# A change to a kernel

A Trainium2 kernel in raw Bass. Each change is traced through the code before it is run; then its result is given, and at the end why.

## The inputs

From the reference program:

~~~python
D_MODEL = 1024
BATCH = 1
SEQ = 512
DEPTH = 2
HEAD_DIM = 64
H_A = 8
KV_RANK = 128
H_IDX = 8
D_IDX = 64
TOPK_MAX = 256
H_B = 8
Q_BLOCK = 128
N_BUCKETS = 32
T5_MAX_DIST = 128
G_C = 8
CHUNK = 128
C_WIDTH = G_C * HEAD_DIM
G_D = 8
D_WIDTH = G_D * HEAD_DIM
CONV_W = 3
D_FF = 2816
N_EVEN = (DEPTH + 1) // 2
N_ODD = DEPTH // 2
ALPHA = (2.0 * DEPTH) ** 0.25
BETA = (8.0 * DEPTH) ** -0.25
LN_EPS = 1e-5
EVEN_WIDTHS = (H_A * HEAD_DIM, KV_RANK, H_IDX * D_IDX, D_IDX, H_IDX,
               H_B * HEAD_DIM, H_B * HEAD_DIM, H_B * HEAD_DIM, H_B)
ODD_WIDTHS = (C_WIDTH, C_WIDTH, D_WIDTH, D_WIDTH, D_WIDTH)
EVEN_PROJ = sum(EVEN_WIDTHS)
ODD_PROJ = sum(ODD_WIDTHS)
EVEN_MIX = H_A * HEAD_DIM + H_B * HEAD_DIM
ODD_MIX = C_WIDTH + D_WIDTH
DEPTH_2 = 1
CTX_LEN = 256
GRID_W = 64
ATT_HEADS = 8
ATT_KV_HEADS = 2
ATT_GROUP = ATT_HEADS // ATT_KV_HEADS
ATT_HEAD_DIM = 64
ATT_WIDTH = ATT_HEADS * ATT_HEAD_DIM
ATT_KV_WIDTH = ATT_KV_HEADS * ATT_HEAD_DIM
ROPE_THETA = 10000.0
def setup_inputs(seed=0):
    out = dict(first_inputs(seed))
    for name, value in second_inputs(seed + 1).items():
        if name != "x":
            out[name + "_2"] = value
    return out
def setup_inputs(seed=0):
    import zlib
    import numpy as np
    out = dict(_drawn_inputs(seed))
    spreads = {}
    factors = {'rel_bias': 3.224,
     'od_sgu_g': 8.0,
     'od_sgu_b': 3.558,
     'ctx_2': 6.271,
     'c_ctx_2': 2.825,
     'b_mod_2': 2.71,
     'g_norm1_2': 8.0,
     'g_q_2': 8.0,
     'g_k_2': 8.0,
     'lb_raw_2': 8.0,
     'g_hg_2': 8.0,
     'g_norm2_2': 8.0,
     'g_final_2': 2.732}
    for name, (base, spread) in spreads.items():
        noise = np.random.default_rng([zlib.crc32(name.encode()), seed]).standard_normal(out[name].shape)
        drawn = base * np.exp(spread * noise) if base else spread * noise
        out[name] = __import__('jax').numpy.asarray(drawn.astype(out[name].dtype))
    for name, factor in factors.items():
        out[name] = (out[name] * factor).astype(out[name].dtype)
    return out
~~~

## The kernel

This version passes the check below. Parts that the changes do not touch are left out, as marked.

~~~python
import math
from contextlib import ExitStack
import concourse.bass as bass
import numpy as np
from concourse import mybir
F32 = mybir.dt.float32
F32R = mybir.dt.float32r
U8 = mybir.dt.uint8
ALU = mybir.AluOpType
ACT = mybir.ActivationFunctionType
AX = mybir.AxisListType
P = 128
# ... lines 13 to 16 left out
LC = 256
HEADS, HD = 8, 64
# ... lines 19 to 36 left out
SB_Q, SB_HQ, SB_HG, SB_K, SB_V, SB_I, SB_FF, SB_FB, SB_N = 0, 4, 8, 12, 13, 14, 18, 22, 26
SB_CTX = SB_K
# ... lines 39 to 42 left out
        self.dram, self.n, self.kt, self.cols = dram, dram.shape[0], kt, kt * P
        self.before, self.next = before, None
# ... lines 45 to 50 left out
        self.sem, self.n = sem, 0
# ... lines 52 to 55 left out
def build(nc, A, out):
    with ExitStack() as ctx:
        def sem(name):
            return ctx.enter_context(nc.semaphore(name))
        place = {"at": (nc.sbuf_base + 31) // 32 * 32}
# ... lines 61 to 79 left out
        ident = keep("ident", [P, P])
        mean_of = keep("mean_of", [P, P])
        cols = keep("cols", [P, A["cols"].shape[1]])
# ... lines 83 to 85 left out
        ARENA = place["at"]
        psum = ctx.enter_context(nc.psum_tensor("psum", [P, 8 * T], F32))
        bank = [psum[:, b * T:(b + 1) * T] for b in range(8)]
        signals = ([sem(f"w_loaded{s}") for s in range(RAW)], sem("w_high"), sem("w_low"), sem("w_used"))
        W, before = {}, None
# ... lines 91 to 247 left out
        far, at = sb("far_bias", [P, HEADS], at=at)
# ... lines 249 to 431 left out
        def rows(h):
            return slice((h % 2) * HD, (h % 2) * HD + HD)
        def blk(i):
            return slice(i * P, (i + 1) * P)
        with nc.Block() as block:
# ... lines 437 to 484 left out
            def _(act):
# ... lines 486 to 501 left out
                def prob_out(i, k):
                    u = unit(i, k)
                    if k < HEADS:
                        dst = pTb[:, k % 2, 0:i + 1, :]
                        if i or k >= 2:
                            act.wait_ge(a["pv_b"], HEADS * i + k - 1)
                    else:
                        dst = pTa[:, 0:i + 1, k % 4, :]
# ... lines 510 to 549 left out
            def _(dve):
# ... lines 551 to 647 left out
                for n, (scale, v, g) in enumerate(((8, 0, "g1"), (32, 0, "g2"), (8, 1, "g1"))):
                    g0 = A["place"][g]
                    nc.vector.scalar_tensor_tensor(gmod[:, n, :], modT[:, scale:scale + KD, v], 1.0, cols[:, g0:g0 + KD],
                                                   ALU.add, ALU.mult).then_inc(a["mod_evac"], 1)
            @block.tensor
            def _(pe):
                for n, t in enumerate((EV_CKV, EV_VB, EV_VB + 1, EV_VB + 2, EV_VB + 3, EV_MISC)):
# ... lines 655 to 658 left out
                    mm.then_inc(a["turned"], 1)
# ... lines 660 to 688 left out
                def turn(i, k):
                    u = unit(i, k)
                    pe.wait_ge(a["norm"], u + 1)
                    if u >= 2:
                        pe.wait_ge(a["prob_out"], u - 1)
                    else:
                        pe.wait_ge(a["turned_out"], 6)
                    for j in range(i + 1):
                        mm = nc.tensor.transpose(bank[3 + u % 2][:, blk(j)], tl[:, u % RING, blk(j)], ident[:, :])
                    mm.then_inc(a["prob_t"], 1)
# ... lines 699 to 755 left out
        sq, at_s = sb("sq", [P, 2, T], at=scratch)
        rstd, at_s = sb("rstd", [P, T], at=at_s)
# ... lines 758 to 762 left out
        s_zsum = sem("z_summed")
        s_out = [sem(f"stored{s}") for s in range(3)]
        nm = {n: sem("norm_" + n) for n in ("off", "sq", "zsq", "mean", "mean_sq", "var", "xc", "sum", "rstd", "y", "affine", "high")}
        count = dict.fromkeys([*nm, "zsum", "tap", "conv", "silu", "hid", "hid_hi", "hid_lo", "warm"], 0)
        ff = {n: sem("ffn_" + n) for n in ("tap", "conv", "silu", "hid", "hid_hi", "hid_lo")}
        def load_table(function):
            n, e = take("warm", 1), A["place"]["eps"]
            nc.scalar.activation(warm[:, n:n + 1], cols[:, e:e + 1], function)
# ... lines 771 to 774 left out
        class Residual(Stage):
# ... lines 776 to 800 left out
            def after_chunk(self, pe, j):
                if j == 0:
                    self.under.tensor(pe)
                if j == 2 and self.gate is None:
                    pe.wait_ge(acc_free[0], self.f0[0] + 2)
                    nc.tensor.matmul(bank[6][:, :], mean_of[:, :], xT[:, 0, :], start=True, stop=True).then_inc(nm["mean"], 1)
# ... lines 807 to 814 left out
            def square(self, act, i, r):
# ... lines 816 to 819 left out
                nc.scalar.activation(tile_sq[:, r % 2, :], xT[:, i * nt + r, :], ACT.Square).then_inc(nm["sq"], 1)
# ... lines 821 to 832 left out
            def vector(self, dve):
# ... lines 834 to 841 left out
                def take_off(i, r):
                    t = i * nt + r
                    x, b = xT[:, t, :], r % 2
                    dve.wait_ge(nm["mean"], self.c["mean"] + 1)
                    dve.wait_ge(acc_free[b], i * (nt // 2) + (self.f0[b] + r // 2 + 2))
                    nc.vector.scalar_tensor_tensor(x, bank[6][:, :], -float(KD), x, ALU.mult, ALU.add).then_inc(nm["off"], 1)
                    dve.wait_ge(nm["off"], i * nt + (self.c["off"] + r + 1))
                    dve.wait_ge(s_zsum, i * nt + (self.c["zsum"] + r + 1))
                    nc.vector.tensor_tensor(zsum[:, :], zsum[:, :], x, ALU.add).then_inc(s_zsum, 1)
                def add_square(i, r):
                    dve.wait_ge(nm["sq"], i * nt + (self.c["sq"] + r + 1))
                    dve.wait_ge(nm["zsq"], i * nt + (self.c["zsq"] + r + 1))
                    nc.vector.tensor_tensor(zsq[:, :], zsq[:, :], tile_sq[:, r % 2, :], ALU.add).then_inc(nm["zsq"], 1)
# ... lines 855 to 883 left out
        def keep_clock(pe, number):
            for _ in range(number):
                nc.tensor.matmul(bank[5][:, 0:P], mean_of[:, :], ident[:, :], start=True, stop=True)
        class Norm(Part):
# ... lines 888 to 900 left out
            def tensor(self, pe):
                if self.kind == "ln":
                    keep_clock(pe, 14)
                    pe.wait_ge(s_zsum, self.zsum)
                    nc.tensor.matmul(bank[6][:, :], mean_of[:, :], zsum[:, :], start=True, stop=True).then_inc(nm["mean"], 1)
                if self.c["rstd"]:
                    pe.wait_ge(nm["rstd"], self.c["rstd"])
# ... lines 908 to 915 left out
                for t in range(KD):
                    pe.wait_ge(nm["sq"], self.at("sq", t))
                    nc.tensor.matmul(bank[7][:, 0:self.n], mean_of[:, :], sq[:, t % 2, 0:self.n],
                                     start=t == 0, stop=t == KD - 1).then_inc(nm["sum"], 1)
            def scalar(self, act):
                load_table(ACT.Ln)
                if self.source:
                    for t in range(KD):
# ... lines 924 to 926 left out
                        nc.scalar.activation(sq[:, t % 2, 0:self.n], self.x[:, t, :], ACT.Square).then_inc(nm["sq"], 1)
                e, r = A["place"]["eps"] + self.eps, rstd[:, 0:self.n]
                if self.kind == "ln":
                    act.wait_ge(nm["mean"], self.at("mean", 0))
# ... lines 931 to 936 left out
                nc.scalar.activation(r, var, ACT.Ln, bias=cols[:, e:e + 1]).then_inc(nm["rstd"], 1)
                act.wait_ge(nm["rstd"], self.at("rstd", 0))
                nc.scalar.activation(r, r, ACT.Exp, scale=-0.5).then_inc(nm["rstd"], 1)
                if self.right:
                    for t in range(KD):
                        act.wait_ge(nm["y"], self.at("y", t))
                        nc.scalar.activation(self.right[0][:, t, :], yt[:, t % 3, 0:self.n], ACT.Identity, bias=self.shift(t),
                                             scale=self.gain(t)).then_inc(nm["high"], 1)
            def centre(self, dve, t):
                if self.kind == "ln" and t < KD:
                    nc.vector.tensor_tensor(self.x[:, t, :], self.x[:, t, :], bank[6][:, :], ALU.subtract).then_inc(nm["xc"], 1)
            def vector(self, dve):
                early = 5
                if self.kind == "ln":
                    dve.wait_ge(nm["mean_sq"], self.at("mean_sq", 0))
                    dve.wait_ge(nm["sum"], self.summed())
                    nc.vector.tensor_tensor(rstd[:, :], bank[7][:, :], rstd[:, :], ALU.subtract).then_inc(nm["var"], 1)
                    for t in range(early):
                        self.centre(dve, t)
                dve.wait_ge(nm["rstd"], self.at("rstd", 1))
                for t in range(KD + 1):
# ... lines 958 to 967 left out
                    if t and self.right:
# ... lines 969 to 972 left out
                        nc.vector.tensor_tensor(self.right[1][:, v, :], full, self.right[0][:, v, :].bitcast(F32),
                                                ALU.subtract).then_inc(self.ready[0], 1)
            def gpsimd(self, pool):
                for t in range(KD):
                    pool.wait_ge(nm["y"], self.at("y", t))
                    dst = self.x[:, t, :] if self.kind == "ln" else ht[:, t % 3, 0:self.n]
# ... lines 979 to 987 left out
        class Up(Stage):
# ... lines 989 to 999 left out
            def scalar(self, act):
                load_table(ACT.Silu)
                self.first_high(act)
                def tile(i, j, ahead):
# ... lines 1004 to 1016 left out
                    if j % 2:
# ... lines 1018 to 1021 left out
                        nc.scalar.activation(hidH[:, i * 2 + j // 2, :], hid[:, :], ACT.Copy).then_inc(ff["hid_hi"], 1)
                chunks(act, self.w.n, tile)
            def vector(self, dve):
                self.first_low(dve)
                def tile(i, j, ahead):
                    b = j % 2
                    if self.taps is not None:
                        acc, y = bank[b], ab[:, b, :]
                        dve.wait_ge(ff["tap"], i * RAW + (self.c["tap"] + j + 1))
                        nc.vector.scalar_tensor_tensor(y[:, 1:T], acc[:, 0:T - 1], self.tap(i, j, 1), y[:, 1:T],
                                                       ALU.mult, ALU.add).then_inc(ff["conv"], 1)
# ... lines 1033 to 1092 left out
        c_ready, s_ctx = sem("c_ready"), sem("ctx_in")
        class ContextNorm(Norm):
# ... lines 1095 to 1097 left out
            def sync(self, sp):
                sp.dma_start(cT[:, :, :], A["cT"]).then_inc(s_ctx, 16)
# ... lines 1100 to 1108 left out
        o = {n: sem("odd_" + n) for n in ("par", "tril", "turned", "own", "square", "rstd", "gz", "tap", "mix", "full", "high")}
# ... lines 1110 to 1113 left out
        class OddMixer(Project):
# ... lines 1115 to 1120 left out
            def sync(self, sp):
                sp.wait_ge(self.w.used, self.w.c0)
                sp.dma_start(sgu_w[:, :, :], A["sgu_w"]).then_inc(o["par"], 16)
                sp.dma_start(sgu_b[:, :, :], A["sgu_b"]).then_inc(o["par"], 16)
                sp.dma_start(sgu_g[:, :], A["sgu_g"]).then_inc(o["par"], 16)
# ... lines 1126 to 1134 left out
            def tensor(self, pe):
# ... lines 1136 to 1139 left out
                for m in range(4):
# ... lines 1141 to 1143 left out
                    mm.then_inc(o["turned"], 1)
# ... lines 1145 to 1159 left out
            def scalar(self, act):
# ... lines 1161 to 1169 left out
                def high(t):
                    act.wait_ge(o["full"], 5 + t if t < 4 else t - 3)
                    nc.scalar.activation(xH[:, t, :], od_hT[:, self.result_tile(t), :], ACT.Copy).then_inc(o["high"], 1)
                for c in range(OD_N - 1):
# ... lines 1174 to 1179 left out
                    if c == 9:
                        act.wait_ge(o["own"], 8)
                        nc.scalar.activation(vst[:, 2, :], vst[:, 1, :], ACT.Ln, bias=cols[:, e:e + 1], scale=1.0 / HD)\
                            .then_inc(o["rstd"], 1)
                        act.wait_ge(o["rstd"], 1)
                        nc.scalar.activation(vst[:, 2, :], vst[:, 2, :], ACT.Exp, scale=-0.5).then_inc(o["rstd"], 1)
# ... lines 1186 to 1198 left out
            def vector(self, dve):
# ... lines 1200 to 1206 left out
                def values_in():
                    for m in range(4):
                        dve.wait_ge(o["turned"], m + 1)
# ... lines 1210 to 1212 left out
                    wait(step(nc.vector.tensor_reduce(vst[:, 0, :], groups(vtm), AX.X, ALU.add)))
# ... lines 1214 to 1219 left out
                def normalise():
                    dve.wait_ge(o["rstd"], 2)
                    wait(7)
                    nc.vector.tensor_tensor(groups(vtm), groups(vtm), per_group(2), ALU.mult).then_inc(o["own"], 1)
                    own.n += 1
                    wait(own.n)
                    dve.wait_ge(o["par"], 48)
                    assert step(nc.vector.tensor_tensor(vtm[:, :, :], vtm[:, :, :],
                                                        sgu_g[:, :].unsqueeze(1).to_broadcast([P, NB, HEADS * HD]), ALU.mult)) == self.normed
# ... lines 1229 to 1287 left out
        sb_hT, at = sb("sb_hT", [P, SB_N, T], at=ARENA)
        sb_hc, at = sb("sb_hc", [P, SB_N - SB_CTX, LC], at=at)
# ... lines 1290 to 1298 left out
        NK = LC + T
        KT = NK // P
        pT2, _ = sb("probs_t", [P, KT, 4, P], at=at)
        rope, at = sb("rope", [P, 4, T], at=at)
        nrot, at = sb("head_rot", [P, 2, T], at=at)
        nsin, at = sb("head_sin", [P, 2, T], at=at)
        turn64, at = sb("rope_turn", [P, P], at=at)
        mean64, at = sb("mean_of_head", [P, P], at=at)
        sec_par = sem("sec_par")
        class ProjectBoth(Stage):
            def sync(self, sp):
                super().sync(sp)
                for tile, dram in ((mean64, "mean64"), (turn64, "turn64"), (rope, "rope")):
                    sp.dma_start(tile[...], A[dram]).then_inc(sec_par, 16)
                sp.wait_ge(sec_par, 48)
            def tensor(self, pe):
                w = self.w
                def tile(i, j):
# ... lines 1317 to 1319 left out
                    products(pe, w, j, (cH, cL), bank[2 + j % 2][:, 0:LC]).then_inc(w.used, 1)
                self.first_chunks(pe)
                tiles(pe, SB_CTX, lambda i, j: self.chunk(pe, i, j), RAW)
                tiles(pe, w.n, tile, SB_CTX)
            def scalar(self, act):
                self.first_high(act)
                def tile(i, j, ahead, both):
                    self.finished(act, i, j)
                    if both:
                        nc.scalar.activation(sb_hc[:, i * RAW + (j - SB_CTX), :], bank[2 + j % 2][:, 0:LC], ACT.Copy)
                    self.emptied(nc.scalar.activation(sb_hT[:, i * RAW + j, :], bank[j % 2][:, :], ACT.Copy), j)
                    self.high(act, i, j, ahead)
                with act.Fori(0, SB_CTX // RAW) as i:
                    for j in range(RAW):
                        tile(i, j, True, False)
                chunks(act, self.w.n, lambda i, j, ahead: tile(i, j, ahead, True), SB_CTX)
# ... lines 1336 to 1341 left out
        kall, at = sb("keys", [P, NK], at=at)
        qst = [xH[:, 4:8, :], xL[:, 4:8, :]]
        kst, at = sb("keys_split", [P, 2, 2, NK], F32R, at=at)
        vall, at = sb("values", [P, KT, P], at=at)
        st2, at = sb("stat2", [P, 3, 32], at=at)
        nrs, _ = sb("head_rstd", [P, 6, T], at=raw_at)
        pr2, at2 = sb("probs2", [P, 4, NK], at=split_at)
        nsq, at2 = sb("head_sq", [P, 2, T], at=at2)
# ... lines 1350 to 1356 stand in the diff
        NR = NT - 1
        GATES_AT = 8
        SUMS_AT = 14
        g = {n: sem("gla_" + n) for n in (
            "lb", "inside", "sig", "fg", "k", "ln", "scan", "diff", "exp",
            "mult", "level", "pred", "since", "to_end", "qe", "kd", "kd_turned", "kd_out", "kv", "state", "ksum", "diag",
            "diag_out", "o", "sq", "mean", "rstd", "y")}
        shared = {n: b[n] for n in ("v_turned", "v_out", "o_hi", "o_lo")}
        VT, OT = 2, NB
        CTX_FF = SB_FF - SB_CTX
        def gate(u):
            return (u % 2) * HG + u // 2
        def bx(u):
            return sb_hT[:, SB_FF + gate(u), :]
        def bc(u):
            return sb_hc[:, CTX_FF + gate(u), :]
        def both(tile, d):
            return tile[:, d * HG:(d + 1) * HG, :]
        gates_x, gates_c = sb_hT[:, SB_FF:SB_FF + U7, :], sb_hc[:, CTX_FF:CTX_FF + U7, :]
        lb = Steps(g["lb"])
        def lb_step(dve, ins):
            dve.wait_ge(g["lb"], lb.mark(ins))
        def lower_bounds(dve):
            r = A["place"]["lb_raw"]
            raw0, raw1 = cols[:, r:r + U7], cols[:, r + U7:r + 2 * U7]
            lb_step(dve, nc.vector.tensor_tensor(lbs[:, 0, :], raw0, raw1, ALU.max))
# ... lines 1383 to 1389 stand in the diff
            lb_step(dve, nc.vector.tensor_scalar(lbs[:, 5, :], lbs[:, 0, :], -1.0, 1.0, ALU.mult, ALU.add))
            lb_step(dve, nc.vector.tensor_scalar(lbs[:, 0, :], lbs[:, 0, :], GATE_FLOOR, None, ALU.max))
            e = A["place"]["g_hg"]
            lb_step(dve, nc.vector.tensor_scalar(gain_hg[:, :], cols[:, e:e + 1], float(P) ** -0.5, None, ALU.mult))
        LB_STEPS = 9
        def sum_gates(dve, u):
            dve.wait_ge(g["ln"], 4)
            x, c = (bx(u), bc(u)) if u % 2 == 0 else (bx(u)[:, ::-1], bc(u)[:, ::-1])
            nc.vector.tensor_tensor_scan(x, inside[:, :], x, 0.0, ALU.mult, ALU.add).then_inc(g["scan"], 1)
            nc.vector.tensor_tensor_scan(c, c, c, 0.0, ALU.add, ALU.bypass).then_inc(g["scan"], 1)
        def head_tile(n):
            return sb_hT[:, SB_K, :] if n == 0 else sb_hc[:, SB_K - SB_CTX, :] if n == 1 else sb_hT[:, SB_Q + n - 2, :]
        def width(n):
            return LC if n == 1 else T
        def turned(v):
# ... lines 1405 to 1433 stand in the diff
        def turns(u):
            return 3 * (u // 2) + (1 if u % 2 == 0 else 3)
        def out_low(dve, i):
            dve.wait_ge(b["o_hi"], i + 1)
            nc.vector.tensor_tensor(xL[:, 0:4, blk(i)], bank[7][:, :].rearrange("p (r q) -> p r q", r=4),
                                    xH[:, 0:4, blk(i)].bitcast(F32), ALU.subtract).then_inc(b["o_lo"], 1)
        U2 = 8 * NB
        with nc.Block() as block:
# ... lines 1442 to 1448 stand in the diff
                pool.wait_ge(g["inside"], 1)
# ... lines 1450 to 1463 stand in the diff
                        for f in (bx(u), bc(u)):
                            nc.gpsimd.tensor_scalar(f, f, lbs[:, 5, t:t + 1], lbs[:, 0, t:t + 1], ALU.mult, ALU.add)\
                                .then_inc(g["fg"], 1)
                        pool.wait_ge(g["fg"], 2 * t + 2)
                        nc.gpsimd.tensor_scalar(kx[:, u, :], bx(u), -1.0, 1.0, ALU.mult, ALU.add).then_inc(g["k"], 1)
                        nc.gpsimd.tensor_scalar(kc[:, u, :], bc(u), -1.0, 1.0, ALU.mult, ALU.add).then_inc(g["k"], 1)
            @block.scalar
            def _(act):
                e = A["place"]["eps"] + 1
                for n in range(NT):
# ... lines 1474 to 1480 stand in the diff
                for n in range(NT):
                    act.wait_ge(b["rstd"], n + 1)
                    r = nrs[:, n, 0:width(n)]
# ... lines 1484 to 1494 stand in the diff
                        for t in (both(gates_x, d), both(gates_c, d)):
                            nc.scalar.activation(t, t, ACT.Ln).then_inc(g["ln"], 1)
                def prob_out(u):
                    r = u % 4
                    if u % 2 == 0 and u >= 4:
                        act.wait_ge(b["pv"], u // 2 - 1)
                    if u % 2:
                        act.wait_ge(b["prob_t"], turns(u) - 1)
                        src = bank[5][:, :].rearrange("s (r j q) -> s j r q", r=2, j=2)
                        nc.scalar.activation(pT2[:, 4:KT, r - 1:r + 1, :], src, ACT.Copy).then_inc(b["prob_out"], 1)
                    act.wait_ge(b["prob_t"], turns(u))
                    nc.scalar.activation(pT2[:, 0:4, r, :], bank[4 + u % 2 * 2][:, :].rearrange("s (j q) -> s j q", j=4),
                                         ACT.Copy).then_inc(b["prob_out"], 1)
                for u in range(U2 + HIGH + 1):
                    if OUT <= u < U2 + OUT:
                        prob_out(u - OUT)
# ... lines 1511 to 1517 stand in the diff
                            act.wait_ge(b["prob_t"], turns(u - 4))
                        nc.scalar.activation(pr2[:, u % 4, :], wide[:, logit_cols(u)], ACT.Exp, bias=st2[:, 0, u:u + 1],
                                             accum_out=st2[:, 1, u:u + 1]).then_inc(b["exp"], 1)
                    if u == U2 + OUT:
                        x = sb_hT[:, SB_HQ:SB_HG + HG, :]
                        nc.scalar.activation(x, x, ACT.Silu)
                    if u >= HIGH and (u - HIGH) % 8 == 7:
                        i = (u - HIGH) // 8
                        act.wait_ge(b["pv"], 4 * i + 4)
                        nc.scalar.activation(xH[:, 0:4, blk(i)], bank[7][:, :].rearrange("p (r q) -> p r q", r=4), ACT.Copy)\
                            .then_inc(b["o_hi"], 1)
# ... lines 1529 to 1563 stand in the diff
                        dve.wait_ge(b["exp"], v + 1)
                        nc.vector.reciprocal(st2[:, 2, v:v + 1], st2[:, 1, v:v + 1]).then_inc(b["recip"], 1)
                    if u < U2:
                        dve.wait_ge(b["logits"], u + 1)
                        nc.vector.tensor_reduce(st2[:, 0, u:u + 1], wide[:, logit_cols(u)], AX.X, ALU.max, negate=True)\
                            .then_inc(b["max"], 1)
                    if 0 <= v < U2:
                        dve.wait_ge(b["recip"], v + 1)
# ... lines 1572 to 1580 stand in the diff
                    if SUMS_AT <= u < SUMS_AT + U7:
                        sum_gates(dve, u - SUMS_AT)
                    if u >= HIGH + 1 and (u - HIGH - 1) % 8 == 7:
# ... lines 1584 to 1616 stand in the diff
                        nc.tensor.matmul(wide[:, c0 + c:c0 + c + k.stop - k.start], q, kst[:, kv, 0, k], start=True, stop=False)
                        mm = nc.tensor.matmul(wide[:, c0 + c:c0 + c + k.stop - k.start], q, kst[:, kv, 1, k], start=False, stop=True)
                    mm.then_inc(b["logits"], 1)
                def turn(u):
                    pe.wait_ge(b["norm"], u + 1)
                    if u >= 2:
                        pe.wait_ge(b["prob_out"], turns(u - u % 2 - 1))
                    for j in range(4, KT):
                        mm = nc.tensor.transpose(bank[5][:, blk(2 * (u % 2) + j - 4)], pr2[:, u % 4, blk(j)], ident[:, :])
                    if u % 2:
                        mm.then_inc(b["prob_t"], 1)
                    for j in range(4):
                        mm = nc.tensor.transpose(bank[4 + u % 2 * 2][:, blk(j)], pr2[:, u % 4, blk(j)], ident[:, :])
                    mm.then_inc(b["prob_t"], 1)
                def values(n):
                    kv, half = (n // 2) % 2, n % 2
# ... lines 1633 to 1635 left out
                    for j in range(KT):
                        mm = nc.tensor.matmul(bank[7][rows(kv), half * 2 * P:(half + 1) * 2 * P], vall[:, j, kv * HD:(kv + 1) * HD],
                                              pT2[:, j, 2 * half:2 * half + 2, :], start=j == 0, stop=j == KT - 1)
                    mm.then_inc(b["pv"], 1)
                for u in range(U2 + HIGH):
                    if u < U2:
                        logits(u)
                    if TURN <= u < U2 + TURN:
                        turn(u - TURN)
# ... lines 1645 to 1655 left out
        eb = sb_hT[:, SB_Q:SB_Q + 2, :]
        kds = (sb_hT[:, SB_Q + 2:SB_Q + 4, :].rearrange("p a t -> p (a t)")[:, 0:5 * P],
               sb_hT[:, SB_K:SB_K + 2, :].rearrange("p a t -> p (a t)")[:, 0:5 * P])
# ... lines 1659 to 1677 left out
        with nc.Block() as block:
# ... lines 1679 to 1687 left out
            def _(pool):
# ... lines 1689 to 1695 left out
                def sum_keys(hd):
                    if hd:
                        pool.wait_ge(g["diag"], hd)
                    else:
                        pool.wait_ge(shared["v_out"], VT + 2 * HG)
                    nc.gpsimd.tensor_tensor(ksum, kx[:, 2 * hd, :], kx[:, 2 * hd + 1, :], ALU.add).then_inc(g["ksum"], 1)
# ... lines 1702 to 1712 left out
                    nc.gpsimd.tensor_tensor(mk, halves(kx[:, u, :], u, l)[1], ek, ALU.mult).then_inc(g["mult"], 1)
# ... lines 1714 to 1718 left out
            def _(act):
# ... lines 1720 to 1733 left out
                def kd_out(u):
                    act.wait_ge(g["kd_turned"], u + 1)
                    if u:
                        act.wait_ge(g["kv"], u)
# ... lines 1738 to 1740 left out
                def read_out(hd, part):
                    if part == 0:
                        act.wait_ge(g["o"], hd + 1)
                        nc.scalar.activation(osq, bank[6][:, :], ACT.Square, scale=HG_SCALE).then_inc(g["sq"], 1)
                    elif part == 1:
                        act.wait_ge(g["mean"], hd + 1)
# ... lines 1747 to 1749 left out
                        nc.scalar.activation(ors, bank[7][:, :], ACT.Ln, bias=cols[:, e:e + 1]).then_inc(g["rstd"], 1)
                        act.wait_ge(g["rstd"], 2 * hd + 1)
                        nc.scalar.activation(ors, ors, ACT.Exp, scale=-0.5).then_inc(g["rstd"], 1)
                    else:
                        act.wait_ge(g["y"], 2 * hd + 2)
                        nc.scalar.activation(xH[:, 4 + hd, :], oy, ACT.Copy).then_inc(shared["o_hi"], 1)
                prepare(0)
                for hd in range(HG):
                    act.wait_ge(shared["v_turned"], VT + 2 * hd + 2)
                    nc.scalar.activation(v_tm7[:, hd, 0:NB, :], bank[3][:, :].rearrange("t (c v) -> t c v", c=NB), ACT.Copy)\
                        .then_inc(shared["v_out"], 1)
                    nc.scalar.activation(v_tm7[:, hd, NB:NB + 2, :], bank[4][:, 0:LC].rearrange("t (c v) -> t c v", c=2), ACT.Copy)\
                        .then_inc(shared["v_out"], 1)
# ... lines 1763 to 1783 left out
            def _(dve):
                def states(u):
                    dve.wait_ge(g["kv"], u + 1)
# ... lines 1787 to 1789 left out
                    nc.vector.tensor_tensor(qe[:, u % 4, :], sb_hT[:, SB_HQ + u // 2, :], eb[:, u % 2, :], ALU.mult).then_inc(g["qe"], 1)
                    S = state[:, u % 4, :, :]
                    nc.vector.tensor_copy(S[:, 0, :], bank[5][:, 0:P]).then_inc(g["state"], 1)
                    for p in range(3):
                        dve.wait_ge(g["state"], 4 * u + p + 1)
                        nc.vector.scalar_tensor_tensor(S[:, p + 1, :], S[:, p, :], eb[:, u % 2, last(u, chunk_at(u, p))],
                                                       bank[5][:, blk(p + 1)], ALU.mult, ALU.add).then_inc(g["state"], 1)
                def read_out(hd, part):
                    if part == 0:
                        dve.wait_ge(g["rstd"], 2 * hd + 2)
# ... lines 1800 to 1803 left out
                        nc.vector.tensor_tensor(oy, oy, sb_hT[:, SB_HG + hd, :], ALU.mult).then_inc(g["y"], 1)
# ... lines 1805 to 1817 left out
                for n in range(JOBS + LAG):
                    if n < JOBS:
# ... lines 1820 to 1826 left out
                        nc.vector.tensor_tensor(dk, border, k, ALU.subtract).then_inc(g["diff"], 1)
# ... lines 1828 to 1836 left out
            def _(pe):
                for hd in range(HG):
                    if hd:
                        pe.wait_ge(shared["v_out"], VT + 2 * hd)
                    for c in range(NB):
                        mm = nc.tensor.transpose(bank[3][:, blk(c)], sb_hT[:, SB_I + hd, blk(c)], ident[:, :])
                    mm.then_inc(shared["v_turned"], 1)
                    for c in range(2):
                        mm = nc.tensor.transpose(bank[4][:, blk(c)], sb_hc[:, SB_I - SB_CTX + hd, blk(c)], ident[:, :])
                    mm.then_inc(shared["v_turned"], 1)
                pe.wait_ge(shared["v_out"], VT + 2 * HG)
                def turn(u):
                    pe.wait_ge(g["kd"], u + 1)
                    if u:
                        pe.wait_ge(g["kd_out"], u)
                    for p in range(3):
                        nc.tensor.transpose(bank[3][:, blk(p)], kds[u % 2][:, blk(p)], ident[:, :])
                    for p in range(2):
                        mm = nc.tensor.transpose(bank[4][:, blk(p)], kds[u % 2][:, blk(3 + p)], ident[:, :])
                    mm.then_inc(g["kd_turned"], 1)
                def sums(u):
# ... lines 1858 to 1866 left out
                    mm.then_inc(g["kv"], 1)
                def diagonal(hd):
# ... lines 1869 to 1871 left out
                    elif hd:
                        pe.wait_ge(g["rstd"], 2 * hd - 3)
# ... lines 1874 to 1891 left out
                def mean(hd):
                    pe.wait_ge(g["sq"], hd + 1)
                    pe.wait_ge(g["diag_out"], min(hd + 2, HG))
                    nc.tensor.matmul(bank[7][:, :], mean_of[:, :], osq, start=True, stop=True).then_inc(g["mean"], 1)
# ... lines 1896 to 1933 left out
def rope_constants():
    half, axis = HD // 4, HD // 2
    turn = np.zeros((HD, HD), np.float32)
# ... lines 1937 to 1949 left out
def level_masks():
# ... lines 1951 to 2031 left out
    column("g_q", np.tile(i["g_q_2"][0], 2)[:, None])
    column("g_k", np.tile(i["g_k_2"][0], 2)[:, None])
# ... lines 2034 to 2040 left out
def kernel(**inputs):
# ... lines 2042 to 2044 left out
    arrays, place = layout({n: np.asarray(v) for n, v in inputs.items()})
    A = {n: nc.dram_tensor(f"in_{n}", v.shape, mybir.dt.from_np(v.dtype), kind="ExternalInput").ap()
# ... lines 2047 to 2052 left out
~~~

## The check

Each version is built for the chip and then run in the instruction-level simulator with its race detector on. The run must end, and the outputs must be finite and agree with the reference within bounds. A version can fail by a data race, a semaphore race, a deadlock, NaN or inf, wrong values, a read of memory that it has not written, or a refusal by the build. The simulator fills memory that was never written with NaN and refuses most reads of bytes that still belong to an earlier tile.

## Change 1, to the kernel above

~~~diff
--- before.py
+++ after.py
@@ -1350,7 +1350,7 @@
         inside, at2 = sb("gla_inside", [P, T], at=at2)
         masks_in = (sb("masks_in0", [P, LEVELS * P], at=raw_at + U7 * T * 4)[0], sb("masks_in1", [P, LEVELS * P], at=at2)[0])
         assert at2 + LEVELS * P * 4 <= split_end
-        b = {n: sem("sec_" + n) for n in ("masks", "sq", "mean", "rstd", "gain", "rot", "cos", "sin", "roped", "k_hi", "k_lo", "q_hi",
+        b = {n: sem("sec_" + n) for n in ("scaled", "sq", "mean", "rstd", "gain", "rot", "cos", "sin", "roped", "k_hi", "k_lo", "q_hi",
                                           "q_lo", "v_turned", "v_out", "logits", "max", "exp", "recip", "norm", "prob_t", "prob_out", "pv", "o_hi", "o_lo")}
         HIGH = PV + 1
         NT = 6
@@ -1383,7 +1383,7 @@
             lb_step(dve, nc.vector.tensor_tensor(lbs[:, 1, :], raw0, lbs[:, 0, :], ALU.subtract))
             lb_step(dve, nc.vector.tensor_tensor(lbs[:, 2, :], raw1, lbs[:, 0, :], ALU.subtract))
         def lower_bounds_end(dve):
-            dve.wait_ge(g["sig"], 1)
+            dve.wait_ge(g["sig"], 5)
             lb_step(dve, nc.vector.tensor_tensor(lbs[:, 3, :], lbs[:, 1, :], lbs[:, 2, :], ALU.add))
             lb_step(dve, nc.vector.reciprocal(lbs[:, 4, :], lbs[:, 3, :]))
             lb_step(dve, nc.vector.tensor_tensor(lbs[:, 0, :], lbs[:, 1, :], lbs[:, 4, :], ALU.mult))
@@ -1405,29 +1405,24 @@
             return v + 1 if v else 0
         def mean_bank(n):
             return bank[n if n < 4 else n + 2][:, 0:width(n)]
-        def keys_high(act):
-            act.wait_ge(b["gain"], 2)
-            act.wait_ge(b["roped"], 1)
+        def keys_high(act, kv):
+            act.wait_ge(b["scaled"], 2)
             for far in range(2):
-                for kv in range(2):
-                    nc.scalar.activation(kst[rows(kv ^ far), kv, 0, :], kall[rows(kv), :], ACT.Copy).then_inc(b["k_hi"], 1)
-        def keys_low(dve):
+                nc.scalar.activation(kst[rows(kv ^ far), kv, 0, :], kall[rows(kv), :], ACT.Copy).then_inc(b["k_hi"], 1)
+        def keys_low(dve, kv):
+            dve.wait_ge(b["k_hi"], 2 * kv + 1)
             for far in range(2):
-                for kv in range(2):
-                    dve.wait_ge(b["k_hi"], kv + 1)
-                    nc.vector.tensor_tensor(kst[rows(kv ^ far), kv, 1, :], kall[rows(kv), :], kst[rows(kv), kv, 0, :].bitcast(F32),
-                                            ALU.subtract).then_inc(b["k_lo"], 1)
+                nc.vector.tensor_tensor(kst[rows(kv ^ far), kv, 1, :], kall[rows(kv), :], kst[rows(kv), kv, 0, :].bitcast(F32),
+                                        ALU.subtract).then_inc(b["k_lo"], 1)
         def query_rows(kv, i):
             return sb_hT[rows(kv), SB_Q:SB_Q + 4, blk(i)]
-        def queries_high(act, i):
-            act.wait_ge(b["roped"], NR)
-            for kv in range(2):
-                nc.scalar.activation(qst[kv][rows(kv), :, blk(i)], query_rows(kv, i), ACT.Copy).then_inc(b["q_hi"], 1)
-        def queries_low(dve, i):
-            for kv in range(2):
-                dve.wait_ge(b["q_hi"], 2 * i + kv + 1)
-                nc.vector.tensor_tensor(qst[kv][rows(1 - kv), :, blk(i)], query_rows(kv, i),
-                                        qst[kv][rows(kv), :, blk(i)].bitcast(F32), ALU.subtract).then_inc(b["q_lo"], 1)
+        def queries_high(act, i, kv):
+            act.wait_ge(b["scaled"], NT)
+            nc.scalar.activation(qst[kv][rows(kv), :, blk(i)], query_rows(kv, i), ACT.Copy).then_inc(b["q_hi"], 1)
+        def queries_low(dve, i, kv):
+            dve.wait_ge(b["q_hi"], 2 * i + kv + 1)
+            nc.vector.tensor_tensor(qst[kv][rows(1 - kv), :, blk(i)], query_rows(kv, i),
+                                    qst[kv][rows(kv), :, blk(i)].bitcast(F32), ALU.subtract).then_inc(b["q_lo"], 1)
         wide = psum[:, :]
         def logit_cols(u):
             return slice((u % 2) * 1024 + 256, (u % 2) * 1024 + 1024)
@@ -1442,7 +1437,7 @@
             @block.sync
             def _(sp):
                 for d in range(2):
-                    sp.dma_start(masks_in[d][:, :], A["level_masks"][d]).then_inc(b["masks"], 16)
+                    sp.dma_start(masks_in[d][:, :], A["level_masks"][d]).then_inc(sec_par, 16)
             @block.gpsimd
             def _(pool):
                 nc.gpsimd.memset(inside[:, :], 1.0).then_inc(g["inside"], 1)
@@ -1450,14 +1445,14 @@
                 nc.gpsimd.memset(inside[:, :].rearrange("p (c t) -> p c t", c=NB)[:, :, 0:1], 0.0).then_inc(g["inside"], 1)
                 for v in range(NR):
                     n = turned(v)
-                    pool.wait_ge(b["gain"], n + 1)
+                    pool.wait_ge(b["gain"], v + 1)
                     if v >= 2:
                         pool.wait_ge(b["roped"], v - 1)
                     nc.gpsimd.tensor_tensor(nrot[:, v % 2, :], head_tile(n), rope[:, 2 if v == 0 else 0, :], ALU.mult)\
                         .then_inc(b["cos"], 1)
+                pool.wait_ge(g["sig"], 4)
                 pool.wait_ge(g["lb"], LB_STEPS)
                 for d in range(2):
-                    pool.wait_ge(g["sig"], 2 * d + 3)
                     for hd in range(HG):
                         u = 2 * hd + d
                         t = gate(u)
@@ -1474,7 +1469,9 @@
                     if n >= 2:
                         act.wait_ge(b["mean"], n - 1)
                     nc.scalar.activation(nsq[:, n % 2, 0:width(n)], head_tile(n), ACT.Square).then_inc(b["sq"], 1)
-                load_table(ACT.Ln)
+                for d in range(2):
+                    for t in (both(gates_x, d), both(gates_c, d)):
+                        nc.scalar.activation(t, t, ACT.Sigmoid).then_inc(g["sig"], 1)
                 for n in range(NT):
                     act.wait_ge(b["mean"], n + 1)
                     nc.scalar.activation(nrs[:, n, 0:width(n)], mean_bank(n), ACT.Ln, bias=cols[:, e:e + 1]).then_inc(b["rstd"], 1)
@@ -1484,11 +1481,9 @@
                     nc.scalar.activation(r, r, ACT.Exp, scale=-0.5).then_inc(b["rstd"], 1)
                 act.wait_ge(g["lb"], 3)
                 nc.scalar.activation(lbs[:, 1:3, :], lbs[:, 1:3, :], ACT.Exp).then_inc(g["sig"], 1)
-                keys_high(act)
-                for d in range(2):
-                    for t in (both(gates_x, d), both(gates_c, d)):
-                        nc.scalar.activation(t, t, ACT.Sigmoid).then_inc(g["sig"], 1)
-                queries_high(act, 0)
+                for kv in range(2):
+                    keys_high(act, kv)
+                    queries_high(act, 0, kv)
                 def gate_logs():
                     for d in range(2):
                         act.wait_ge(g["k"], 2 * HG * (d + 1))
@@ -1511,7 +1506,8 @@
                     if u == GATES_AT:
                         gate_logs()
                     if u < U2 and u % 8 == 4 and u // 8 + 1 < NB:
-                        queries_high(act, u // 8 + 1)
+                        for kv in range(2):
+                            queries_high(act, u // 8 + 1, kv)
                     if u < U2:
                         act.wait_ge(b["max"], u + 1)
                         if u >= 4:
@@ -1529,35 +1525,40 @@
             @block.vector
             def _(dve):
                 lower_bounds(dve)
+                def gain_of(n):
+                    at_g = A["place"]["g_k" if n < 2 else "g_q"]
+                    return cols[:, at_g:at_g + 1]
+                for v in range(NR):
+                    n = turned(v)
+                    dve.wait_ge(b["sq"], n + 1)
+                    nc.vector.tensor_scalar(head_tile(n), head_tile(n), gain_of(n), None, ALU.mult).then_inc(b["gain"], 1)
                 for n in range(2):
                     dve.wait_ge(b["v_turned"], n + 1)
                     c = 2 if n == 0 else 4
                     nc.vector.tensor_copy(vall[:, 0:2, :] if n == 0 else vall[:, 2:6, :],
                                           bank[4 + n][:, 0:c * P].rearrange("s (j d) -> s j d", j=c)).then_inc(b["v_out"], 1)
-                def normalise(n):
-                    at_g = A["place"]["g_k" if n < 2 else "g_q"]
-                    dst = kall[:, 0:LC] if n == 1 else head_tile(n)
-                    dve.wait_ge(b["rstd"], NT + n + 1)
-                    nc.vector.scalar_tensor_tensor(dst, head_tile(n), cols[:, at_g:at_g + 1], nrs[:, n, 0:width(n)], ALU.mult, ALU.mult)\
-                        .then_inc(b["gain"], 1)
-                def turn(v):
+                for v in range(NR):
                     dve.wait_ge(b["rot"], v + 1)
                     if v >= 2:
                         dve.wait_ge(b["roped"], v - 1)
-                    nc.vector.tensor_tensor(nsin[:, v % 2, :], bank[2 + v % 2][:, :], rope[:, 3 if v == 0 else 1, :], ALU.mult)\
+                    nc.vector.tensor_tensor(nsin[:, v % 2, :], bank[4 + v % 2][:, :], rope[:, 3 if v == 0 else 1, :], ALU.mult)\
                         .then_inc(b["sin"], 1)
                     dve.wait_ge(b["sin"], v + 1)
                     dve.wait_ge(b["cos"], v + 1)
-                    dst = kall[:, LC:NK] if v == 0 else head_tile(turned(v))
-                    nc.vector.tensor_tensor(dst, nrot[:, v % 2, :], nsin[:, v % 2, :], ALU.add).then_inc(b["roped"], 1)
+                    nc.vector.tensor_tensor(head_tile(turned(v)), nrot[:, v % 2, :], nsin[:, v % 2, :], ALU.add).then_inc(b["roped"], 1)
                 for n in range(NT):
-                    normalise(n)
-                    if n >= 2:
-                        turn(n - 2)
-                turn(NR - 1)
+                    dve.wait_ge(b["rstd"], NT + n + 1)
+                    if n == 1:
+                        nc.vector.scalar_tensor_tensor(kall[:, 0:LC], head_tile(n), gain_of(n), nrs[:, n, 0:LC], ALU.mult, ALU.mult)\
+                            .then_inc(b["scaled"], 1)
+                    else:
+                        dve.wait_ge(b["roped"], n if n else 1)
+                        nc.vector.tensor_tensor(kall[:, LC:NK] if n == 0 else head_tile(n), head_tile(n), nrs[:, n, :], ALU.mult)\
+                            .then_inc(b["scaled"], 1)
+                for kv in range(2):
+                    keys_low(dve, kv)
+                    queries_low(dve, 0, kv)
                 lower_bounds_end(dve)
-                keys_low(dve)
-                queries_low(dve, 0)
                 for u in range(U2 + HIGH + 2):
                     v = u - 2
                     if 0 <= v < U2:
@@ -1572,9 +1573,10 @@
                         t = pr2[:, v % 4, :]
                         nc.vector.tensor_scalar(t, t, st2[:, 2, v:v + 1], None, ALU.mult).then_inc(b["norm"], 1)
                     if u < U2 and u % 8 == 4 and u // 8 + 1 < NB:
-                        queries_low(dve, u // 8 + 1)
+                        for kv in range(2):
+                            queries_low(dve, u // 8 + 1, kv)
                     if u < 2:
-                        dve.wait_ge(b["masks"], 32)
+                        dve.wait_ge(sec_par, 80)
                         nc.vector.tensor_copy(level_mask[:, u, :], masks_in[u][:, :])
                     if u == SUMS_AT:
                         dve.wait_ge(g["inside"], 2)
@@ -1584,33 +1586,37 @@
                         out_low(dve, (u - HIGH - 1) // 8)
             @block.tensor
             def _(pe):
-                for s in range(2):
-                    mm = nc.tensor.transpose(bank[4][:, blk(s)], sb_hc[:, SB_V - SB_CTX, blk(s)], ident[:, :])
-                mm.then_inc(b["v_turned"], 1)
-                for s in range(4):
-                    mm = nc.tensor.transpose(bank[5][:, blk(s)], sb_hT[:, SB_V, blk(s)], ident[:, :])
-                mm.then_inc(b["v_turned"], 1)
                 for n in range(NT):
                     pe.wait_ge(b["sq"], n + 1)
                     nc.tensor.matmul(mean_bank(n), mean64[:, :], nsq[:, n % 2, 0:width(n)], start=True, stop=True)\
                         .then_inc(b["mean"], 1)
+                    if n == 1:
+                        for s in range(2):
+                            mm = nc.tensor.transpose(bank[4][:, blk(s)], sb_hc[:, SB_V - SB_CTX, blk(s)], ident[:, :])
+                        mm.then_inc(b["v_turned"], 1)
+                        for s in range(4):
+                            mm = nc.tensor.transpose(bank[5][:, blk(s)], sb_hT[:, SB_V, blk(s)], ident[:, :])
+                        mm.then_inc(b["v_turned"], 1)
                 for v in range(NR):
-                    pe.wait_ge(b["gain"], turned(v) + 1)
+                    pe.wait_ge(b["gain"], v + 1)
                     if v >= 2:
                         pe.wait_ge(b["sin"], v - 1)
                     else:
-                        pe.wait_ge(b["rstd"], 4)
-                    nc.tensor.matmul(bank[2 + v % 2][:, :], turn64[:, :], head_tile(turned(v)), start=True, stop=True)\
+                        pe.wait_ge(b["v_out"], v + 1)
+                    nc.tensor.matmul(bank[4 + v % 2][:, :], turn64[:, :], head_tile(turned(v)), start=True, stop=True)\
                         .then_inc(b["rot"], 1)
-                pe.wait_ge(b["v_out"], 2)
-                pe.wait_ge(b["k_hi"], 4)
-                pe.wait_ge(b["k_lo"], 4)
+                for n in range(2 * NT):
+                    pe.wait_ge(b["rstd"], n + 1)
+                    nc.tensor.matmul(bank[5][:, 0:P], mean64[:, :], mean64[:, :], start=True, stop=True)
                 def logits(u):
                     i, kv, r = u // 8, (u // 4) % 2, u % 4
                     if u >= 2:
                         pe.wait_ge(b["exp"], u - 1)
-                    if u % 8 == 0:
-                        pe.wait_ge(b["q_lo"], 2 * i + 2)
+                    if i == 0 and r == 0:
+                        pe.wait_ge(b["k_hi"], 2 * kv + 2)
+                        pe.wait_ge(b["k_lo"], 2 * kv + 2)
+                    if r == 0:
+                        pe.wait_ge(b["q_lo"], 2 * i + kv + 1)
                     q = qst[kv][:, r, blk(i)]
                     c0 = (u % 2) * 1024
                     for c, k in ((256, slice(0, LC)), (512, slice(LC, NK))):
~~~

### Trace

1. The hunks in order.
 - Semaphore "scaled" replaces "masks" in `b`.
 - `lower_bounds_end` waits `g["sig"]` 5 instead of 1.
 - `keys_*` and `queries_*` take `kv` and wait on "scaled".
 - The mask DMAs increment `sec_par`, whose wait becomes 80.
 - gpsimd waits `gain` v+1 and one `sig` 4.
 - ACT runs the Sigmoids before the Ln/Exp of the head norms, and one `load_table` goes.
 - DVE multiplies by the gain first, copies the values out, does the rotation, then multiplies by `nrs` ("scaled").
 - PE moves the value transposes to n == 1, rotates into `bank[4 + v % 2]` instead of `bank[2 + v % 2]`, and adds 12 matmuls into `bank[5][:, 0:P]`.
 - The logits waits are split by kv.

2. `sec_par`: does a second set of increments confuse an old wait? ProjectBoth raises it to 48 with three DMAs, and the sync engine itself runs `sp.wait_ge(sec_par, 48)` before issuing the masks. The later total is 48 + 32 = 80, so `dve.wait_ge(sec_par, 80)` needs all five. The Trainium skill states that only the full 16 per DMA means its data landed, and 80 is exactly that full sum. This closes.

3. `sig`: the four Sigmoids give 1 to 4 and the Exp on `lbs[:, 1:3, :]` gives 5, all from ACT. DVE waits for 5 before reading lbs 1 and 2. gpsimd waits 4, which covers all gate tiles, and then `lb` 9. The Exp waits `lb` 3, which DVE raises at its very start. There is no cycle: `lower_bounds_end` now follows `queries_low(0)`, but nothing before it waits on gpsimd's `fg` or `k`. ACT waits on `k` only in `gate_logs` at u = 8, after DVE has left `lower_bounds_end` behind.

4. Gain loop: turned gives n = 0, 2, 3, 4, 5. DVE waits `sq` n+1, so the Square has read `head_tile(n)` before it is overwritten in place. ACT's Square n waits `mean` n−1, and PE's mean n waits `sq` n+1. Neither waits on DVE, so no cycle forms. Tile 1 gets its gain in the "scaled" step through `gain_of(n)`.

5. Is the mathematics kept? `nrs` comes from `mean64`, the mean of a head, so it has one value per token and head. The turn mixes rows within a head, so multiplying by `nrs` after the rotation gives the same as before it. The square still sees the tile before the gain. No value difference follows.

6. Value transposes: PE writes bank 4 (2 blocks) and bank 5 (4 blocks) at n = 1. DVE copies them out after `v_turned` 1 and 2. Rotation v = 0 waits `v_out` 1 before writing bank 4, and v = 1 waits `v_out` 2 before bank 5. The removed `pe.wait_ge(b["v_out"], 2)` is therefore covered for the later reads of `vall`.

7. Rotation loop, v = 0 to 4: banks 4, 5, 4, 5, 4. For v ≥ 2 PE waits `sin` v−1:
 - v = 2 waits sin 1, so bank 4 of v = 0 has been read;
 - v = 3 waits sin 2, so bank 5 of v = 1 has been read;
 - v = 4 waits sin 3, so bank 4 of v = 2 has been read.

 On the DVE side, `roped` v+1 follows rot v+1 and cos v+1, so overwriting the head tile is ordered behind both of its readers. `nrot` and `nsin` slots are guarded by `roped` v−1.

8. The added matmuls come directly after v = 4 on PE: `pe.wait_ge(b["rstd"], n + 1)` and then `nc.tensor.matmul(bank[5][:, 0:P], mean64[:, :], mean64[:, :], ...)`, for n = 0 to 11. Who still uses bank 5? The v = 3 rotation wrote it, and DVE reads it in `nc.vector.tensor_tensor(nsin[:, v % 2, :], bank[4 + v % 2][:, :], ...)`, which increments `sin` to 4. PE's last wait on `sin` is 3, at v = 4. Does any `rstd` value imply sin 4?

9. `rstd` is raised by ACT alone: six Ln, each after `mean` n+1, then six Exp, each after `rstd` n+1. `mean` is raised by PE after `sq`, and `sq` by ACT's Squares. The Sigmoids in between wait on nothing from DVE. The first DVE-dependent ACT wait, `lb` 3, comes after the twelfth `rstd`. So rstd 1 to 12 can all be reached with DVE anywhere in its rotation loop.

10. Timing of the pair: after sin 3, DVE still waits cos 3, writes `roped` 3, and only then starts the v = 3 read of bank 5. PE is released by the same sin 3, runs v = 4 into bank 4, and goes on into the first new matmul. `rstd` 1 is long reachable by then. The write to columns 0 to 127 of bank 5 has no ordering with a read of all 512 columns. The skill's PSUM page has two engines on the same bank and quadrant raise a collision, with wrong data to the reader. The old code rotated in banks 2 and 3 and had no such fill-in matmul. This is an unordered write against a read, and no printed line closes it.

11. "scaled": n = 0 waits `roped` 1, n ≥ 2 waits `roped` n (v = n−1), and all wait `rstd` NT+n+1. ACT's `keys_high` waits 2, which covers both parts of `kall`. `queries_high` waits 6. In `keys_low`, far = 0 and 1 both read `kst[rows(kv), kv, 0]`, made by the first `k_hi` of that kv, count 2kv+1. Logits at kv need `k_hi`, `k_lo` 2kv+2 and `q_lo` 2i+kv+1, and all are reached.

12. Overlays: `pT2` starts where `rope` starts, and its 6·4·128·4 = 12288 bytes cover `rope` (8192) and `nrot` (4096). Its first write is on ACT after the wait for scaled 6, which follows `roped` 5 and so every read of both. `mean64` lies beyond it, so the new matmuls' operand is intact and written. Fp32 128×128 operands into one bank are legal.

13. Weighing: no cycle, no missing data and no illegal operand was found. The one fault is the twelve fill-in matmuls writing bank 5 without waiting for sin 4, against the v = 3 sin read. The missing order holds on every schedule, so the race detector is expected to report it before any value comparison could matter.

Verdict before the run: it fails with a data race (chance of passing: 4 in 100).

### Result

The version failed with a data race.

~~~text
PsumBankConflict: PSUM bank conflict (core 0): PE WRITE(psum) and the earlier DVE READ(psum) both use PSUM bank 5, partitions 0-31, and nothing orders them: the earlier instruction is DVE instruction #1329 and engine PE is only synchronized with DVE instructions through #1327.
Prior Instruction I-9358 : DVE TensorTensor wait:S[sec_roped]>=2 out=[dt.float32@head_sin_3280_set+512:[[1024, 128], [1, 512]]] in=[dt.float32@psum_set+2560:[[4096, 128], [1, 512]], dt.float32@rope_3278_set+512:[[2048, 128], [1, 512]]] op=AluOpType.mult  update:S[sec_sin]++1
Current Instruction I-9685 :  PE Matmult wait:S[sec_rstd]>=1 out=[dt.float32@psum_set+2560:[[4096, 128], [1, 128]]] in=[dt.float32@mean_of_head_3282_set:[[128, 128], [1, 128]], dt.float32@mean_of_head_3282_set:[[128, 128], [1, 128]]] start_tensor_calc=True stop_tensor_calc=True tile_size=(128, 128) tile_position=(0, 0) 
~~~

## Trying a fix

Step 10 found it: offset 2560 is bank 5, the matmul waiting `rstd` 1 is the first fill-in, and DVE #1329, waiting `roped` 2, is the v = 3 read. PE's sync through #1327 is `sin` 3. PE lacks `sin` 4, which is `NR - 1`.

~~~diff
--- before.py
+++ after.py
@@ -1606,4 +1606,5 @@
                     nc.tensor.matmul(bank[4 + v % 2][:, :], turn64[:, :], head_tile(turned(v)), start=True, stop=True)\
                         .then_inc(b["rot"], 1)
+                pe.wait_ge(b["sin"], NR - 1)
                 for n in range(2 * NT):
                     pe.wait_ge(b["rstd"], n + 1)
~~~

`sin` 4 is raised by the v = 3 read itself, so all twelve fill-ins follow the last read of bank 5; v = 4 stays in bank 4. No cycle appears: `sin` 4 needs `rot` 4, already issued on PE, and `roped` 2, which needs `cos` 2 and `rot` 2. The fifth `sin` comes from DVE in order, after the counted ones. What remains is a fault that the first one hid, in the later head or attention steps. Chance of passing: 89 in 100.

The patched version passed the check.

The run confirms that the order was missing; it was not run on a chip. The patch cures the fault and gives up only the running of the fillers before the v = 3 read has ended. Bank 0, whose `mean` read precedes `rstd` 1, is another place, untried. The forecast's "the last read of bank 5" is too wide: `prob_out` later reads it through `src = bank[5][:, :]`, after newer transposes. Its cycle argument leaves out `cos` 3, which `sin` 4 follows in DVE order; gpsimd raises `cos` 3 after `gain` 3 and `roped` 1, so there is still no cycle.

## Why change 1 failed

The deciding rule is in the Trainium skill's PSUM page: a TensorE write and a VectorE read of one bank and quadrant need an order between them, whichever columns each touches. Before the change the rotation used banks 2 and 3, and PE wrote no filler behind it. On a chip the result could be `PSUM_COLLISION` and wrong data for the reader if the accesses overlap in time. A filler that lands before the read replaces columns 0 to 127 of its input without any collision. Neither was tried on a chip.

The trace in hindsight. The forecast before the run was right. Steps 8 to 10 decided it and hold against the message. Step 1 is wrong in one detail: only `keys_high` and `queries_high` wait on "scaled", while `keys_low` and `queries_low` wait on `k_hi` and `q_hi`.

The patched version keeps the semaphore split, the value transposes, the rotation order and the fillers on `mean64`, and passes. The doubts closed in steps 2 to 7, 11 and 12 therefore stay closed in the simulator, though no run tested those hunks alone.

To carry over. When filler matmuls are added, check that they are ordered after every earlier read or write by another engine of the bank and quadrants they write; here the final wait of a two-bank rotation covered the v = 2 read and not the v = 3 read.
